# A change to a kernel

A Trainium2 kernel in raw Bass. Each change is traced through the code before it is run; then its result is given, and at the end why.

## The inputs

From the reference program:

~~~python
D_MODEL = 1024
BATCH = 1
SEQ = 256
DEPTH = 2
CONV_WIDTH = 512
CONV_GROUPS = 8
CONV_K = 3
MLA_HEADS = 8
MLA_Q_LORA = 256
MLA_KV_LORA = 128
MLA_NOPE = 64
MLA_ROPE = 32
MLA_V = 64
MLA_QK = MLA_NOPE + MLA_ROPE
ROPE_THETA = 10000.0
DIL_PATTERNS = ((128, 1), (512, 4), (2048, 16))
DIL_GROUPS = len(DIL_PATTERNS)
DIL_HEADS = 8
DIL_HEAD_DIM = 64
DIL_WIDTH = DIL_HEADS * DIL_HEAD_DIM
N_BRANCH = 3
Q_BLOCK = 128
EPS = 1e-6
SPLIT_SIZES = ((CONV_WIDTH,) * 4
               + (MLA_Q_LORA, MLA_KV_LORA, MLA_ROPE, MLA_HEADS * MLA_V)
               + (DIL_GROUPS * DIL_WIDTH,) * 3 + (DIL_WIDTH,)
               + (N_BRANCH * D_MODEL,))
SPLIT_POINTS = tuple(int(v) for v in np.cumsum(SPLIT_SIZES)[:-1])
N_IN = int(sum(SPLIT_SIZES))
DEPTH_2 = 1
CTX_LEN = 256
GRID_W = 64
HEAD_DIM = 64
GQA_HEADS = 8
GQA_KV_HEADS = 2
GQA_GROUP = GQA_HEADS // GQA_KV_HEADS
DIFF_HEADS = 4
DIFF_V_DIM = 2 * HEAD_DIM
MIX_WIDTH = GQA_HEADS * HEAD_DIM + DIFF_HEADS * DIFF_V_DIM
def setup_inputs(seed=0):
    out = dict(first_inputs(seed))
    for name, value in second_inputs(seed + 1).items():
        if name != "x":
            out[name + "_2"] = value
    return out
def setup_inputs(seed=0):
    import zlib
    import numpy as np
    out = dict(_drawn_inputs(seed))
    spreads = {}
    factors = {'conv_b': 3.55,
     'q_a_norm_g': 8.0,
     'kv_a_norm_g': 8.0,
     'mla_q_norm_g': 7.841,
     'mla_k_norm_g': 7.309,
     'dil_q_norm_g': 8.0,
     'dil_k_norm_g': 6.934,
     'g_attn_2': 4.295,
     'gqa_q_norm_2': 8.0,
     'gqa_k_norm_2': 8.0,
     'diff_subln_2': 22.935,
     'b_router_2': 42.808,
     'b_in_2': 52.11,
     'b_out_2': 64.0,
     'g_ffn_2': 7.562}
    for name, (base, spread) in spreads.items():
        noise = np.random.default_rng([zlib.crc32(name.encode()), seed]).standard_normal(out[name].shape)
        drawn = base * np.exp(spread * noise) if base else spread * noise
        out[name] = jnp.asarray(drawn.astype(out[name].dtype))
    for name, factor in factors.items():
        out[name] = (out[name] * factor).astype(out[name].dtype)
    return out
~~~

## The kernel

This version passes the check below. Parts that the changes do not touch are left out, as marked.

~~~python
from contextlib import ExitStack
import concourse.bass as bass
from concourse import mybir
F32 = mybir.dt.float32
F32R = mybir.dt.float32r
I32 = mybir.dt.int32
ALU = mybir.AluOpType
ACT = mybir.ActivationFunctionType
AX = mybir.AxisListType
P = 128
T = 256
TT = T // P
D = 1024
DC = D // P
LAYERS = 2
EPS = 1e-6
W = 512
HALF = 64
MQK, MROPE, MHEADS = 96, 32, 8
GROUPS, DHEADS = 3, 8
NEXP = 32
# ... lines 22 to 28 left out
MRING = 6
TILE = 8 * W
# ... lines 31 to 35 left out
ADAS = 4
STACK = 2 * ADAS
ADA_HEAD = [1, 5]
# ... lines 39 to 51 left out
PREP = len(UNITS)
# ... lines 53 to 73 left out
BANKS = 4
SHORT = [u for u, x in enumerate(UNITS) if x[0] in ("mq", "mkv")]
BANK = [BANKS + (SHORT.index(u) + 1) % 2 if u in SHORT else (u - sum(v < u for v in SHORT)) % BANKS
# ... lines 77 to 160 left out
BFLIPS = [("turn", u) for u in range(BFIRST)]
# ... lines 162 to 167 left out
PAIRS = NEXP // 2
PARKED, NPARK = PAIRS, 2
HELD = NPARK + 1
HELD_ONE = 25
# ... lines 172 to 191 left out
def build(nc, c_in, xT, ctxT, consts, layer_params, block_params, w_in, w_uq, w_ukv, w_out_a, w_out_b, w_out_c,
          w_o, w_ada, w_qkv, w_o2, e_in, eb_in, e_out, eb_out, out, sizes=None, debug=None):
    PER = sizes or CHAINED
    with ExitStack() as ctx:
        def sb(name, shape, dt=F32):
            return ctx.enter_context(nc.sbuf_tensor(name, shape, dt))
        def sem(name):
            return ctx.enter_context(nc.semaphore(name))
        with ExitStack() as before_block:
            def early(name, shape, dt):
                return before_block.enter_context(nc.sbuf_tensor(name, shape, dt))
# ... lines 203 to 209 left out
        ring = sb("ring", [P, MRING, TILE])
        held_last = sb("held_last", [P, TILE])
        cst = sb("cst", [P, NCP])
        ones = sb("ones", [P, P])[:]
# ... lines 214 to 216 left out
        mod = sb("mod", [P, 48, 2])
# ... lines 218 to 226 left out
        with ExitStack() as before_space:
            before_space.enter_context(nc.sbuf_tensor("before_latent", [P, LATENT_AT], F32))
            latent_r = before_space.enter_context(nc.sbuf_tensor("latent_r", [P, 2 * MHEADS, T], F32R))
        HC_AT = 9912
        with ExitStack() as before_space:
            before_space.enter_context(nc.sbuf_tensor("before_context", [P, HC_AT], F32))
# ... lines 233 to 298 left out
        bvarx = take(T)
        brsx = take(T)
# ... lines 301 to 329 left out
        xs = take(DC, P)
# ... lines 331 to 365 left out
        tok_var = take(TT)
        tok_root = take(TT)
        tok_rs = take(TT)
# ... lines 369 to 383 left out
        def b_(name, i=0, n=None):
            a, m = BP[name]
            return bpar[:, a + i:a + i + (n or m)]
        ident = c_("ident")
        spare = CP["cosm"][0]
        assert CP["dist"][0] + CP["dist"][1] >= spare + D + W
        bin_fold = cst[:, spare + D:spare + D + W]
        pieces = [cst[:, spare:spare + D]] + [space[:, a:a + D] for a in piece_at]
        bank = [ctx.enter_context(nc.psum_tensor(f"bank{i}", [P, W], F32)) for i in range(BANKS)]
        score = ctx.enter_context(nc.psum_tensor("score", [P, 2 * W], F32))
        flip = ctx.enter_context(nc.psum_tensor("flip", [P, W], F32))
        mixed = ctx.enter_context(nc.psum_tensor("mixed", [P, W], F32))
        loaded = sem("loaded")
# ... lines 397 to 402 stand in the diff
        x_loaded = [sem(f"x_loaded{i}") for i in range(2)]
        ones_ready = sem("ones_ready")
# ... lines 405 to 412 left out
        landed = [sem(f"landed{i}") for i in range(MRING)]
# ... lines 414 to 448 left out
        bvar = sem("bvar")
        broot = sem("broot")
        bh_ready = sem("bh_ready")
# ... lines 452 to 480 left out
        table_ready = sem("table_ready")
        mlanded = [sem(f"mlanded{i}") for i in range(MRING)]
# ... lines 483 to 488 stand in the diff
        act_turned = sem("act_turned")
        act_in = sem("act_in")
        sel_turned = sem("sel_turned")
        spread_in = sem("spread_in")
# ... lines 493 to 509 left out
        def bank_of(u):
            return bank[BANK[u]] if BANK[u] < BANKS else (mixed, score[:, W:2 * W])[BANK[u] - BANKS]
# ... lines 512 to 521 left out
        def ada_place(l, k):
            if l == 0 or k == 0 or k >= ADA_HEAD[l]:
# ... lines 524 to 531 left out
        def raw_part(l, k):
            tl, u = SPLIT[k // 4]
            if UNITS[u][0] == "merge":
                return ring[:, slot_of(l, tl), :].rearrange("p (c n) -> p c n", c=4)[:, :, (k % 4) * T:(k % 4 + 1) * T]
            n = LORA if k < 4 else W
            return ring[:, slot_of(l, tl), :].rearrange("p (c n) -> p c n", c=DC)[:, 2 * (k % 4):2 * (k % 4) + 2, 0:n]
# ... lines 538 to 553 left out
        def raw_quarter(i, q):
            return ring[:, BSLOT[BSPLIT[i]], :].rearrange("p (c n) -> p c n", c=DC)[:, 2 * q:2 * q + 2, :]
# ... lines 556 to 572 left out
        S_JOBS, S_SUB = 2, 2 + NBJ
        S_FINAL = S_SUB + 1
        F_MOE = len(BFLIPS)
        def tok_place(t, q):
            return ((flip[:, :], score[:, 0:W])[t], (score[:, W:2 * W], bank[BBANK[BQKV]][:, :])[t])[q]
# ... lines 578 to 584 left out
        def block_sync(sp):
# ... lines 586 to 588 left out
            def block_tile(tl):
# ... lines 590 to 594 left out
                sp.dma_start(ring[:, slot_, :].rearrange("p (c n) -> p c n", c=DC)[:, :, 0:width],
# ... lines 596 to 603 left out
            sp.dma_start(held_last[:], e_in[HELD_ONE].rearrange("(p j r) n -> p j (r n)", p=P, j=4)[:, 0, :]
                         ).then_inc(last_landed, 16)
            sp.wait_ge(unit_done, bdone(BLAST[0]))
# ... lines 607 to 619 stand in the diff
                    if j == 3:
                        sp.wait_ge(lin_done, m)
                    elif j == 5:
                        sp.wait_ge(eout_done, m)
# ... lines 624 to 630 stand in the diff
            sp.wait_ge(unit_done, bdone(BLAST[3]))
            block_tile(7)
# ... lines 633 to 635 left out
            for j in (1, 5):
                expert_tile(e_in[0], e_out[0], j)
# ... lines 638 to 641 left out
            for j in (3, 0):
                expert_tile(e_in[0], e_out[0], j)
# ... lines 644 to 650 left out
            for k in range(4):
                sp.dma_start(pieces[k], held[:, k * D:(k + 1) * D]).then_inc(parked, 16)
            sp.wait_ge(table_ready, 1)
            for j, last in ((4, BLAST[5]), (2, NBU - 1)):
                sp.wait_ge(unit_done, bdone(last))
                expert_tile(e_in[0], e_out[0], j)
            park_tile(1)
            with sp.Fori(1, PARKED) as e:
                expert(e, e)
            expert(PARKED + 1, PARKED, range(HELD))
            expert(PARKED, PARKED, range(HELD, MRING))
            expert(PARKED + 1, PARKED + 1, range(HELD, MRING))
# ... lines 663 to 670 stand in the diff
                with sp.Fori(0, n_jobs) as i:
                    e = sp.value_load(jobi[0:1, bass.ds(i, 1)], min_val=0, max_val=NEXP - 1)
                    expert(e, i + NEXP)
# ... lines 674 to 692 left out
        def block_tensor(pe):
# ... lines 694 to 700 left out
            def place(u):
                return bank[BBANK[u]], ring[:, BSLOT[BUNITS[u][1]], :].rearrange("p (c n) -> p c n", c=DC)
            pe.wait_ge(bsquared, 1)
            for c in range(DC):
                ins = pe.matmul(score[:, 0:T], ones, ctx_squares[:, c, :], start=c == 0, stop=c == DC - 1)
            ins.then_inc(scored, 1)
            def project(u, parts=(0, 1)):
# ... lines 708 to 722 left out
                for c in range(4 * parts[0], 4 * parts[-1] + 4):
                    if kind not in ("kb", "vb"):
                        n = 256 if kind == "ka" else W
                        if u in (0, BCTX):
                            pe.wait_ge(bh_ready, (DC if u else 0) + c + 1)
# ... lines 728 to 814 left out
            for j in range(NBJ + 1):
                if j < NBJ:
                    if j == 1:
                        pe.wait_ge(flip_free, FLIP0 + BFIRST + 1)
                    if j == NGQA:
                        last = max(f for f, x_ in enumerate(BFLIPS) if x_[0] == "turn")
                        pe.wait_ge(flip_free, FLIP0 + last + 2)
# ... lines 822 to 834 left out
            def idle(dst, n):
                for _ in range(n):
                    pe.matmul(dst, ones, ones, start=True, stop=True)
# ... lines 838 to 840 left out
            for i in range(2 * DIFFS):
                ins = pe.matmul(score[:, i * HALF:(i + 1) * HALF], hc[:, i // TT, (i % TT) * P:(i % TT + 1) * P],
                                ones[:, 0:HALF], start=True, stop=True)
# ... lines 844 to 847 left out
            idle(flip[:, 0:P], 4)
            pe.wait_ge(score_free, score_left(S_SUB + 1))
            for k in range(2):
                pe.wait_ge(diag_ready, k + 1)
                for i in range(4 * k, 4 * k + 4):
                    ins = pe.matmul(score[:, i * P:(i + 1) * P], ones, sub_diag[:, i, :], start=True, stop=True)
                ins.then_inc(spread_done, 1)
            def tokens(i):
# ... lines 856 to 863 left out
                for t in range(TT):
                    for c in (2 * i, 2 * i + 1):
                        at = (c % 4) * P
                        ins = pe.transpose(tok_place(t, c // 4)[:, at:at + P], x[:, c, t * P:(t + 1) * P], ident)
                ins.then_inc(x_turned, 1)
                if i == 2:
                    pe.matmul(base_place[:, 0:NEXP], ones, wr_sum, start=True, stop=True).then_inc(base_done, 1)
                for t in range(TT):
                    for c in (2 * i, 2 * i + 1):
                        ins = pe.matmul(mixed[:, t * NEXP:(t + 1) * NEXP], x[:, c, t * P:(t + 1) * P], wr_gain[:, c, :],
                                        start=c == 0 and t == 0, stop=c == DC - 1, skip_group_check=True)
# ... lines 875 to 881 left out
            for c in range(DC):
                ins = pe.matmul(gain_place[:, 0:2 * DC], b_("slide", 16 * (DC - 1 - c), P), spot[:, c, :], start=c == 0,
                                stop=c == DC - 1)
            ins.then_inc(gains_turned, 1)
            idle(bank[BBANK[NBU - 1]][:, 0:P], 8)
# ... lines 887 to 889 left out
            pe.matmul(mixed[:, 32:64], c_("before"), chosen[:, 1, :], start=True, stop=False)
            pe.matmul(mixed[:, 32:64], ones, chosen[:, 0, :], start=False, stop=True)
# ... lines 892 to 902 stand in the diff
                for i in range(4):
                    for t in range(TT):
                        ins = pe.matmul(dst[:, i * P:(i + 1) * P], hTM[:, t, (4 * q + i) * P:(4 * q + i + 1) * P],
# ... lines 906 to 912 stand in the diff
                        tile_ = held_last[:]
                    wk = tile_[:, (2 * r + which) * D:(2 * r + which + 1) * D]
                    if here and j == NPARK:
                        wk = pieces[2 * r + which]
                    for blk in range(2):
                        ins = pe.matmul(score[HALF * blk:HALF * blk + HALF, which * W:(which + 1) * W],
                                        xs[:, 2 * j + r, HALF * hh:HALF * hh + HALF], wk[:, blk * W:(blk + 1) * W],
                                        start=j == 0 and r == 0, stop=j == 3 and r == 1)
                    return ins
                pe.wait_ge(glu_free, m + 1)
                pe.wait_ge(lin_free, m + 1)
                for j in range(3):
                    if here and j < HELD:
                        pe.wait_ge(parked, 16 * (NPARK + 4))
                    elif last and j == 0:
                        pe.wait_ge(last_landed, 16)
                    else:
                        fewer = (behind and j < HELD) + (after and j == 0)
                        pe.wait_ge(mlanded[j], m * 16 + 16 - 16 * fewer)
                    for r in range(2):
                        for which in range(2):
                            ins = product(j, r, which)
                    ins.then_inc(mused, 1)
                    if j == 1:
                        pe.wait_ge(onehot_ready, biased)
                        for which in range(2):
# ... lines 939 to 947 stand in the diff
                pe.wait_ge(act_in, m + 2)
                pe.wait_ge(eout_free, m + 1)
                for half in range(2):
                    pe.wait_ge(mlanded[4 + half], m * 16 + 16)
                    for a in range(4):
                        for side in range(2):
                            blk = side if hh == 0 else 1 - side
                            ins = pe.matmul(mixed[HALF * side:HALF * side + HALF, :],
                                            actT[:, hh, a * P + HALF * half:a * P + HALF * half + HALF],
                                            ring[:, 4 + half, a * D + blk * W:a * D + (blk + 1) * W],
                                            start=half == 0 and a == 0, stop=half == 1 and a == 3)
                    ins.then_inc((mused, eout_done)[half], 1)
            def turn_act(m, hh):
                pe.wait_ge(act_ready, m + 1)
                for a in range(4):
                    ins = pe.transpose(glu_bank[:, a * P:(a + 1) * P], lin[:, hh, a::4], ident)
                ins.then_inc(act_turned, 1)
            def turn_sel(n):
                pe.wait_ge(selg_ready, n)
                for half in range(2):
                    for t in range(TT):
                        ins = pe.transpose(flip[:, half * T + t * P:half * T + (t + 1) * P],
                                           selg[:, t, half * P:(half + 1) * P], ident)
                ins.then_inc(sel_turned, 1)
            def scatter(chunks):
                for c in chunks:
                    ins = pe.matmul(bank[c // 2][:, (c % 2) * T:(c % 2 + 1) * T],
                                    ys[:, c // 4, (c % 4) * P:(c % 4 + 1) * P], spread[:, c // 4, :], start=False,
                                    stop=False, skip_group_check=True)
# ... lines 977 to 982 left out
            gather(0, flip)
# ... lines 984 to 986 left out
            for t in range(TT):
                ins = pe.matmul(mixed[0:NEXP, t * P:(t + 1) * P], gate[:, t, :], ident, start=True, stop=True)
            ins.then_inc(mixed_done, 1)
            def two_experts(i, first=False, here=False, behind=False, last=False, after=False, more=True):
                pe.wait_ge(rows_in, i * 2 + 2)
                pe.wait_ge(act_in, i * 2 + 1)
# ... lines 993 to 1013 stand in the diff
                expert_out(i * 2 + 1, 1)
            pe.wait_ge(bpar_loaded, 16 * (3 + FOLD))
            two_experts(0, first=True)
            with pe.Fori(1, PARKED // 2) as i:
                two_experts(i)
            two_experts(PARKED // 2, here=True)
            pe.wait_ge(table_ready, 2)
            n_jobs = pe.value_load(jobi[0:1, MAXJOBS:MAXJOBS + 1], min_val=0, max_val=MAXJOBS)
            with pe.Fori(PARKED // 2 + 1, HELD_ONE // 2) as i:
                two_experts(i, behind=True)
            two_experts(HELD_ONE // 2, behind=True, last=True)
            with pe.Fori(HELD_ONE // 2 + 1, PAIRS - 1) as i:
                two_experts(i, behind=True, after=True)
            two_experts(PAIRS - 1, behind=True, after=True, more=False)
            pe.wait_ge(eout_free, NEXP + 1)
            pe.wait_ge(last_rows, 1)
            pe.wait_ge(spread_in, PAIRS + 1)
            for i in range(DC // 2):
                scatter((2 * i, 2 * i + 1)).then_inc(sum_ready, 1)
            with pe.If(n_jobs > 0):
                with pe.Fori(0, n_jobs) as i:
                    pe.wait_ge(rows_in, i * 2 + 2 * PAIRS)
                    pe.wait_ge(sel_ready, i + PAIRS + 1)
                    gather(0, flip)
                    gather(1, lin_bank)
                    pe.wait_ge(rows_in, i * 2 + 2 * PAIRS + 2)
                    turn_sel(i + PAIRS + 1)
                    expert_in(i + NEXP, 0, i + PAIRS + 1, behind=True, after=True)
                    turn_act(i + NEXP, 0)
                    expert_out(i + NEXP, 0)
                    pe.wait_ge(spread_in, i + PAIRS + 2)
                    pe.wait_ge(eout_free, i + NEXP + 2)
                    scatter(range(DC)).then_inc(scattered, 1)
# ... lines 1047 to 1054 stand in the diff
                act.activation(brsx, bvarx, ACT.Sqrt).then_inc(broot, 1)
            for s, (dst, which) in enumerate(((h, 0), (hc, 1))):
                stream_root(s + 1, s)
                for c in range(DC):
                    act.wait_ge(bscaled, s * DC + c + 1)
                    act.activation(dst[:, c, :], dst[:, c, :], ACT.Identity,
                                   bias=mod[:, c, which:which + 1]).then_inc(bh_ready, 1)
            def evacuate_block(u):
                kind, _, who = BUNITS[u]
                b = bank[BBANK[u]]
                if kind in ("qa", "ka"):
# ... lines 1066 to 1072 left out
                    act.activation(rs, var, ACT.Sqrt).then_inc(brootu, 1)
# ... lines 1074 to 1079 left out
            def unturn(u):
# ... lines 1081 to 1083 left out
                v = flip[:, :].rearrange("p (a t) -> p a t", t=P)
# ... lines 1085 to 1141 left out
            act.wait_ge(bvar, 3)
            act.activation(sub_root, sub_var, ACT.Sqrt).then_inc(broot, 1)
# ... lines 1144 to 1151 left out
            act.activation(tok_root, tok_var, ACT.Sqrt).then_inc(tok_root_ready, 1)
            act.wait_ge(tok_rs_ready, 1)
            for q in range(2):
                for t in range(TT):
                    act.activation(hTM[:, t, :].rearrange("p (k a) -> p a k", k=DC)[:, q * HALF:(q + 1) * HALF, :],
                                   tok_place(t, q).rearrange("p (a k) -> p a k", k=DC), ACT.Copy,
                                   scale=tok_rs[:, t:t + 1]).then_inc(tok_in, 1)
# ... lines 1159 to 1164 left out
            def gathered(n, q):
                act.wait_ge(gathered_half, n)
                src = (flip[:, :], score[:, W:2 * W])[q]
                for i in range(4):
                    k = 4 * q + i
                    ins = act.activation(xs[:, k, :], src[:, i * P:(i + 1) * P], ACT.Identity, scale=places_[:, k:k + 1],
                                         bias=places_[:, DC + k:DC + k + 1])
                ins.then_inc(rows_in, 1)
            def sel_spread(n):
                act.wait_ge(sel_turned, n)
                act.activation(spread.rearrange("p a t -> p (a t)"), flip[:, :], ACT.Copy).then_inc(spread_in, 1)
            def tanh(m, hh):
                act.wait_ge(glu_free, m + 2)
                act.activation(tanh_g, glu, ACT.Tanh, scale=GLU_ALPHA / 2).then_inc(glu_tanh, 1)
            def turned_in(m, hh):
                act.wait_ge(act_turned, m + 1)
                act.activation(actT[:, hh, :], score[:, 0:W], ACT.Copy).then_inc(act_in, 1)
            act.sem_inc(act_in, 1)
            act.sem_inc(spread_in, 1)
# ... lines 1184 to 1186 left out
            with act.Fori(0, PAIRS - 1) as i:
# ... lines 1188 to 1196 left out
            sel_spread(PAIRS)
# ... lines 1198 to 1202 left out
            with act.If(n_jobs > 0):
                with act.Fori(0, n_jobs) as i:
                    gathered(i * 2 + 2 * PAIRS + 1, 0)
                    gathered(i * 2 + 2 * PAIRS + 2, 1)
                    sel_spread(i + PAIRS + 1)
                    tanh(i + NEXP, 0)
                    turned_in(i + NEXP, 0)
# ... lines 1210 to 1216 stand in the diff
            dve.wait_ge(bpar_loaded, 32)
            lv = b_("lam").rearrange("p (a n) -> p a n", a=4)
# ... lines 1219 to 1221 left out
            DONE_ADA = LAYERS * 4 * ADAS
            link(dve.tensor_tensor(mod[:, 0:DONE_ADA, :], mod[:, 0:DONE_ADA, :],
                                   to([P, DONE_ADA, 2], b_("b_ada", 0, DONE_ADA), 2), ALU.add))
            SH1, SC1, GT1, SH2, SC2, GT2 = (DC * i for i in range(6))
            def scaled(dst, src, s):
                link(dve.scalar_tensor_tensor(out=gs[:, 0, :], in0=mod[:, SC1:SC1 + DC, s], scalar=1.0,
                                              in1=b_("g_attn"), op0=ALU.add, op1=ALU.mult))
                dve.wait_ge(scored, SCORE0 + s + 1)
                at = (1 - s) * W
                dve.tensor_scalar(bvarx, score[:, at:at + T], 1.0 / D, EPS, ALU.mult, ALU.add).then_inc(score_free, 1)
                dve.wait_ge(score_free, SCORE0 + s + 2)
                dve.sem_inc(bvar, 1)
                dve.wait_ge(broot, s + 1)
                link(dve.reciprocal(brsx, brsx))
                for c in range(DC):
                    dve.scalar_tensor_tensor(out=dst[:, c, :], in0=src[:, c, :], scalar=gs[:, 0, c:c + 1], in1=brsx,
# ... lines 1238 to 1252 left out
            def evacuate_block(u):
# ... lines 1254 to 1263 left out
                if kind in ("qa", "ka"):
# ... lines 1265 to 1269 left out
                    dve.tensor_scalar(var[:, 0:a], ssum[:, 0:a], 1.0 / HALF, EPS, ALU.mult, ALU.add).then_inc(bvaru, 1)
# ... lines 1271 to 1354 left out
            dve.tensor_scalar(sub_var, score[:, 0:W:HALF], 1.0 / P, EPS, ALU.mult, ALU.add).then_inc(score_free, 1)
            dve.wait_ge(score_free, SCORE0 + S_SUB + 2)
            dve.sem_inc(bvar, 1)
            dve.wait_ge(broot, 3)
# ... lines 1359 to 1402 left out
            dve.tensor_scalar(tok_var, tok_ssq, 1.0 / D, EPS, ALU.mult, ALU.add).then_inc(tok_var_ready, 1)
            dve.wait_ge(tok_root_ready, 1)
            dve.reciprocal(tok_rs, tok_root).then_inc(tok_rs_ready, 1)
# ... lines 1406 to 1478 left out
            link(dve.tensor_tensor(jt2, jt, to(jshape, c_("expert")), ALU.mult))
# ... lines 1480 to 1486 left out
            def activate(m, hh):
                dve.wait_ge(glu_done, m + 1)
                dve.tensor_scalar(glu, score[:, 0:W], GLU_LIMIT, None, ALU.min).then_inc(glu_free, 1)
# ... lines 1490 to 1498 left out
            def expert_rows(m, hh, both=True):
                dve.wait_ge(eout_done, m + 1)
                ins = dve.tensor_copy(ys[0:HALF, hh, :], mixed[0:HALF, :])
                if both:
                    ins = dve.tensor_copy(ys[HALF:P, 1 - hh, :], mixed[HALF:P, :])
                ins.then_inc(eout_free, 1)
            def two_experts(i, last=False):
                activate(i * 2, 0)
                if not last:
# ... lines 1508 to 1511 left out
                expert_rows(i * 2 + 1, 1, both=not last)
# ... lines 1513 to 1516 left out
            with dve.Fori(1, PAIRS - 1) as i:
# ... lines 1518 to 1522 left out
            base[0] = (PAIRS - 1) * PER["pair"] + mark
            steps[0] = 0
            masks_of(PAIRS - 1)
            two_experts(PAIRS - 1, last=True)
            assert steps[0] == PER["pair"], steps[0]
            mark2 = mark + PAIRS * PER["pair"] + 1
            with dve.If(n_jobs > 0):
                dve.wait_ge(sum_ready, DC // 2)
                steps[0], base[0] = 0, mark + PAIRS * PER["pair"]
                link(dve.memset(selg, 0.0))
                with dve.Fori(0, n_jobs) as i:
# ... lines 1534 to 1550 left out
            for c in range(DC):
                if c % 2 == 0:
                    dve.wait_ge(sum_ready, c // 2 + 1)
                ins = dve.scalar_tensor_tensor(out=x[:, c, :], in0=bank[c // 2][:, (c % 2) * T:(c % 2 + 1) * T],
                                               scalar=mod[:, GT2 + c, 0:1], in1=x[:, c, :], op0=ALU.mult, op1=ALU.add)
# ... lines 1556 to 1567 stand in the diff
        def columns(weights, a, n):
            return weights[:, a:a + n].rearrange("(c p) n -> p c n", p=P)
        @block.sync
        def _(sp):
# ... lines 1572 to 1588 left out
            def slot(n):
                return ring[:, slot_of(layer_now[0], n), :].rearrange("p (c n) -> p c n", c=DC)
            for l in range(LAYERS):
# ... lines 1592 to 1596 left out
                def ada_half(n, l):
                    if n >= ADA_HEAD[l]:
                        sp.wait_ge(ada_done, l * STACK + (n if n > ADA_HEAD[l] else 1))
                    elif l:
# ... lines 1601 to 1607 stand in the diff
                for n, a in enumerate(starts):
                    if l and n == 0:
# ... lines 1610 to 1613 left out
                    tile(l, n, slot(n)[:, :, 0:width], columns(wl, a, width))
                    if n == 0 and l == 0:
# ... lines 1616 to 1622 stand in the diff
                wol = w_o[bass.ds(l, 1)].rearrange("a k n -> (a k) n")
                for n in range(2):
                    tile(l, 25 + n, slot(25 + n), columns(wol, n * W, W))
                if l + 1 < LAYERS:
                    layer_now[0] = l + 1
                    tile(l + 1, 0, slot(0)[:, :, 0:LORA],
# ... lines 1629 to 1635 stand in the diff
                sp.dma_start(out, x[:]).then_inc(stored, 16)
                sp.wait_ge(stored, 16)
# ... lines 1638 to 1640 left out
        def _(pe):
# ... lines 1642 to 1645 left out
            def unit(l, u):
# ... lines 1647 to 1659 left out
                else:
# ... lines 1661 to 1668 left out
                    for i in range(2):
                        m = slice(i * P, (i + 1) * P)
                        for c in range(4):
                            for y_, w_ in ((y_hi, hi), (y_lo, hi), (y_hi, lo)):
                                ins = pe.matmul(b[:, i * T:(i + 1) * T], w_[:, c, m], y_[br][:, c, :],
                                                start=c == 0 and i == 0 and y_ is y_hi and w_ is hi,
# ... lines 1675 to 1681 stand in the diff
                k = QUARTER[u] + q
                if q == 0:
                    bank_left(l, u)
# ... lines 1685 to 1689 left out
                for who in range(2):
# ... lines 1691 to 1699 left out
                    else:
                        for half in range(2):
                            m = (2 * who + half) * P
                            for i in range(2):
                                c = 2 * q + i
                                for x_, w_ in ((h_hi, w_hi), (h_lo, w_hi), (h_hi, w_lo)):
                                    ins = pe.matmul(b[:, half * T:(half + 1) * T], w_[:, k % PARTS, i, m:m + P],
                                                    x_[:, c, :],
                                                    start=c == 0 and half == 0 and x_ is h_hi and w_ is w_hi,
                                                    stop=c == DC - 1 and w_ is w_lo, skip_group_check=True)
# ... lines 1710 to 1713 left out
            def turn(l, u):
# ... lines 1715 to 1727 left out
                for i, (m, blk) in enumerate(blocks):
                    ins = pe.transpose(flip[0:m, i * P:(i + 1) * P], blk, ident)
# ... lines 1730 to 1752 left out
            def values(l, j):
# ... lines 1754 to 1767 left out
                for r, blocks in enumerate(ROUNDS[j]):
                    pe.wait_ge(flip_free, l * NTR + first_flip(j) + r + 2)
                    pt = turned[:, (FIRST_ROUND[j] + r) % 2, :]
                    for i, (w, c) in enumerate(blocks):
                        half = slice(HALF * w, HALF * w + HALF)
                        if job[0] == "mla":
                            a = (0, P, P)[c]
                            v = mv[:, (0, 0, 1)[c], (hd + w) * HALF:(hd + w + 1) * HALF]
                            first, last = c < 2, c != 1
                        else:
# ... lines 1778 to 1780 left out
                            first, last = c == 0, c == 3
# ... lines 1782 to 1795 left out
            for l in range(LAYERS):
# ... lines 1797 to 1816 left out
                last = max(u for u in range(PREP) if BANK[u] == BANKS + 1)
                pe.wait_ge(free_of(last), freed(l, last))
                pe.wait_ge(rows_ready, l + 1)
                for j in range(NJ + 1):
# ... lines 1821 to 1826 left out
                    if j == 0:
                        last = max(u for u in range(PREP) if BANK[u] == BANKS)
                        pe.wait_ge(free_of(last), freed(l, last))
# ... lines 1830 to 1842 left out
        def _(act):
# ... lines 1844 to 1856 left out
            def root(l, u):
                act.wait_ge(var_ready, l * NG + MEAN_OF[u] + 1)
                act.activation(rs, var, ACT.Sqrt).then_inc(rs_ready, 1)
# ... lines 1860 to 1933 left out
            def unflip_probs(l, j, r):
# ... lines 1935 to 1939 left out
                act.activation(turned[:, rr % 2, 0:n], flip[:, 0:n], ACT.Copy).then_inc(flip_free, 1)
# ... lines 1941 to 1986 left out
            for l in range(LAYERS):
                layer_now[0] = l
                act.wait_ge(score_free, l * NS + 2)
                act.activation(rsx, varx, ACT.Sqrt).then_inc(rsx_ready, 1)
# ... lines 1991 to 1993 left out
                for u in range(PREP):
# ... lines 1995 to 2005 left out
                    if ADA_AFTER[l].get(GROUP_END.get(u)) == STACK - 1:
                        act.wait_ge(ada_done, (l + 1) * STACK)
                        act.activation(modrow, score[:, T:2 * T], ACT.Copy).then_inc(rows_ready, 1)
# ... lines 2009 to 2030 left out
                act.activation(stat[:, 0, 15:16], ones[:, 0:1], ACT.Sqrt)
# ... lines 2032 to 2044 left out
        def _(pool):
# ... lines 2046 to 2079 left out
            if debug != "layers":
                tl = BSPLIT[1]
                for q in range(4):
                    pool.wait_ge(bhi_done, 4 + q + 1)
                    pool.tensor_tensor(low_of(tl)[:, 2 * q:2 * q + 2, :], raw_quarter(1, q),
                                       high_of(tl)[:, 2 * q:2 * q + 2, :], ALU.subtract).then_inc(values_low, 1)
        @block.vector
        def _(dve):
            steps = [0]
            base = [0]
            def link(ins):
# ... lines 2091 to 2093 left out
            dve.memset(ones, 1.0).then_inc(ones_ready, 1)
# ... lines 2095 to 2111 left out
            def mean(dst, src, n):
                return dve.tensor_scalar(dst, src, 1.0 / n, EPS, ALU.mult, ALU.add)
            def heads(v, n):
                return v.rearrange("p (a b) -> p a b", b=n)
            def rotate(v, cos, sin, n):
                a = v.shape[1]
                r0 = rope[:, 0, 0:a * n].rearrange("p (a two n) -> p a two n", a=a, two=2)
                r1 = rope[:, 1, 0:a * n].rearrange("p (a two n) -> p a two n", a=a, two=2)
# ... lines 2120 to 2130 left out
            def gained_tables():
                dve.wait_ge(bpar_loaded, 32)
                for kind, name in (("qa", "gqa_q"), ("ka", "gqa_k")):
                    cos, sin = gained[kind]
                    g = b_(name)
# ... lines 2136 to 2313 left out
            for l in range(LAYERS):
# ... lines 2315 to 2318 left out
                dve.tensor_scalar(varx, score[:, W:W + T], 1.0 / D, EPS, ALU.mult, ALU.add).then_inc(score_free, 1)
# ... lines 2320 to 2361 left out
def constants():
# ... lines 2363 to 2390 left out
    out["expert"] = np.broadcast_to(np.tile(np.arange(NEXP), 3), (P, 96))
# ... lines 2392 to 2453 left out
~~~

## The check

Each version is built for the chip and then run in the instruction-level simulator with its race detector on. The run must end, and the outputs must be finite and agree with the reference within bounds. A version can fail by a data race, a semaphore race, a deadlock, NaN or inf, wrong values, a read of memory that it has not written, or a refusal by the build. The simulator fills memory that was never written with NaN and refuses most reads of bytes that still belong to an earlier tile.

## Change 1, to the kernel above

~~~diff
--- before.py
+++ after.py
@@ -397,6 +397,7 @@
         par_loaded = sem("par_loaded")
         uq_loaded = sem("uq_loaded")
         ada_landed = sem("ada_landed")
+        border_landed = [sem(f"border_landed{i}") for i in range(ADA_HEAD[1])]
         ada_done = sem("ada_done")
         par_ready = sem("par_ready")
         c_loaded = sem("c_loaded")
@@ -483,6 +484,10 @@
         parked = sem("parked")
         last_landed = sem("last_landed")
         last_rows = sem("last_rows")
+        root_turned = sem("root_turned")
+        final_diag = sem("final_diag")
+        roots_spread = sem("roots_spread")
+        half_landed = sem("half_landed")
         mused = sem("mused")
         gathered_half = sem("gathered_half")
         rows_in = sem("rows_in")
@@ -607,13 +612,18 @@
             block_tile(4)
             sp.wait_ge(unit_done, bdone(BLAST[2]))
             block_tile(6)
-            def expert_tile(we, wo, j):
+            def expert_tile(we, wo, j, halves=False):
+                if j == 3 and halves:
+                    two = we.rearrange("(p j r) n -> p j r n", p=P, j=4)
+                    sp.dma_start(ring[:, 3, 0:2 * D], two[:, 3, 0, :]).then_inc(half_landed, 16)
+                    sp.dma_start(ring[:, 3, 2 * D:4 * D], two[:, 3, 1, :]).then_inc(mlanded[3], 16)
+                    return
                 if j < 4:
                     src = we.rearrange("(p j r) n -> p j (r n)", p=P, j=4)[:, j, :]
                 else:
                     src = wo.rearrange("(b p a) n -> p b (a n)", p=P, b=2)[:, j - 4, :]
                 sp.dma_start(ring[:, j, :], src).then_inc(mlanded[j], 16)
-            def expert(e, m, tiles=range(MRING)):
+            def expert(e, m, tiles=range(MRING), halves=False):
                 we = e_in[bass.ds(e, 1)].rearrange("a k n -> (a k) n")
                 wo = e_out[bass.ds(e, 1)].rearrange("a k n -> (a k) n")
                 for j in tiles:
@@ -624,7 +634,7 @@
                     else:
                         sp.wait_ge(mused, m * 4 + (0, 1, 2, 3, 3)[j] + 1)
                     sp.sem_inc(asked, 1)
-                    expert_tile(we, wo, j)
+                    expert_tile(we, wo, j, halves)
             def park_tile(j):
                 sp.dma_start(park[:, j, :], e_in[PARKED].rearrange("(p j r) n -> p j (r n)", p=P, j=4)[:, j, :]
                              ).then_inc(parked, 16)
@@ -663,8 +673,9 @@
             with sp.Fori(PARKED + 2, HELD_ONE) as e:
                 expert(e, e)
             expert(HELD_ONE, HELD_ONE, range(1, MRING))
-            with sp.Fori(HELD_ONE + 1, NEXP) as e:
+            with sp.Fori(HELD_ONE + 1, NEXP - 1) as e:
                 expert(e, e)
+            expert(NEXP - 1, NEXP - 1, halves=True)
             sp.wait_ge(table_ready, 2)
             n_jobs = sp.value_load(jobi[0:1, MAXJOBS:MAXJOBS + 1], min_val=0, max_val=MAXJOBS)
             with sp.If(n_jobs > 0):
@@ -892,11 +903,12 @@
             pe.matmul(mixed[:, 64:96], ones, chosen[:, 0, :], start=True, stop=False)
             pe.matmul(mixed[:, 64:96], ones, chosen[:, 1, :], start=False, stop=True).then_inc(mixed_done, 1)
             idle(bank[BBANK[NBU - 1]][:, 0:P], 6)
-            def bias_out():
+            def bias_ready():
                 pe.wait_ge(mixed_free, MIXED0 + M_END + 1)
                 for b in range(BANKS):
                     pe.wait_ge(bank_free[b], bfreed(NBU - BANKS + b))
-                for c in range(DC):
+            def bias_out(chunks):
+                for c in chunks:
                     pe.matmul(bank[c // 2][:, (c % 2) * T:(c % 2 + 1) * T], bout[0:NEXP, c * P:(c + 1) * P],
                               gateT[0:NEXP, :], start=c % 2 == 0, stop=False, skip_group_check=True)
             def gather(q, dst):
@@ -906,7 +918,7 @@
                                         sel[:, t, :], start=t == 0, stop=t == TT - 1)
                 ins.then_inc(gathered_half, 1)
             glu_bank, lin_bank = score[:, 0:W], score[:, W:2 * W]
-            def expert_in(m, hh, biased, here=False, behind=False, last=False, after=False):
+            def expert_in(m, hh, biased, here=False, behind=False, last=False, after=False, halves=False):
                 def product(j, r, which):
                     tile_ = park[:, j, :] if here and j < NPARK else ring[:, j, :]
                     if last and j == 0:
@@ -939,9 +951,15 @@
                             for blk in range(2):
                                 pe.matmul(score[HALF * blk:HALF * blk + HALF, which * W:(which + 1) * W],
                                           onehot[:, hh, 2 * which + blk, :], bin_fold, start=False, stop=False)
+                if halves:
+                    pe.wait_ge(spread_in, PAIRS + 1)
+                    idle(flip[:, 0:P], 4)
+                    pe.wait_ge(half_landed, 16)
+                    for which in range(2):
+                        product(3, 0, which)
                 pe.wait_ge(mlanded[3], m * 16 + 16)
                 for which in range(2):
-                    for r in range(2):
+                    for r in range(1 if halves else 0, 2):
                         ins = product(3, r, which)
                     ins.then_inc((glu_done, lin_done)[which], 1)
             def expert_out(m, hh):
@@ -993,21 +1011,29 @@
                 expert_in(i * 2, 0, i + 1, here, behind, after=after)
                 pe.wait_ge(eout_free, i * 2 + 1)
                 if first:
-                    bias_out()
+                    bias_ready()
+                    bias_out(range(0, 5))
+                    turn_act(i * 2, 0)
+                    bias_out(range(5, DC))
+                    expert_out(i * 2, 0)
+                    turn_sel(i + 1)
                 else:
                     pe.wait_ge(spread_in, i + 1)
                     scatter(range(0, 6))
-                turn_act(i * 2, 0)
-                if not first:
+                    turn_act(i * 2, 0)
                     scatter(range(6, DC))
-                turn_sel(i + 1)
-                expert_out(i * 2, 0)
-                expert_in(i * 2 + 1, 1, i + 1, behind=here or behind, last=last, after=after)
+                    turn_sel(i + 1)
+                    expert_out(i * 2, 0)
+                expert_in(i * 2 + 1, 1, i + 1, behind=here or behind, last=last, after=after, halves=not more)
                 if more:
                     pe.wait_ge(spread_in, i + 2)
                     pe.wait_ge(sel_ready, i + 2)
                     gather(0, flip)
+                else:
+                    idle(flip[:, 0:P], 11)
                 turn_act(i * 2 + 1, 1)
+                if not more:
+                    idle(flip[:, 0:P], 5)
                 if more:
                     pe.wait_ge(lin_free, i * 2 + 3)
                     gather(1, lin_bank)
@@ -1047,8 +1073,14 @@
             for c in range(DC):
                 if c % 2 == 0:
                     pe.wait_ge(bsquared, 3 + c // 2)
-                ins = pe.matmul(score[:, 0:T], ones, h[:, c, :], start=c == 0, stop=c == DC - 1)
+                for t in range(TT):
+                    ins = pe.matmul(score[:, t * HALF:(t + 1) * HALF], h[:, c, t * P:(t + 1) * P], ones[:, 0:HALF],
+                                    start=c == 0 and t == 0, stop=c == DC - 1, skip_group_check=True)
             ins.then_inc(scored, 1)
+            for t in range(TT):
+                pe.wait_ge(final_diag, t + 1)
+                ins = pe.matmul(score[:, W + t * P:W + (t + 1) * P], ones, xs[:, t, :], start=True, stop=True)
+            ins.then_inc(roots_spread, 1)
         def block_scalar(act):
             def stream_root(n, s):
                 act.wait_ge(bvar, n)
@@ -1210,7 +1242,8 @@
             for i in range(DC // 2):
                 act.wait_ge(x_ready, i + 1)
                 act.activation(h[:, 2 * i:2 * i + 2, :], x[:, 2 * i:2 * i + 2, :], ACT.Square).then_inc(bsquared, 1)
-            stream_root(4, S_FINAL)
+            act.wait_ge(bvar, 4)
+            act.activation(tok_root, tok_var, ACT.Sqrt).then_inc(broot, 1)
         def block_vector(dve, link, steps, base):
             def to(shape, v, axis=1):
                 return v.unsqueeze(axis).broadcast_to(shape)
@@ -1556,12 +1589,15 @@
                 if c % 2 == 1:
                     ins.then_inc(x_ready, 1)
             dve.wait_ge(scored, SCORE0 + S_FINAL + 1)
-            dve.tensor_scalar(bvarx, score[:, 0:T], 1.0 / D, EPS, ALU.mult, ALU.add).then_inc(bvar, 1)
+            dve.tensor_scalar(tok_var, score[:, 0:TT * HALF:HALF], 1.0 / D, EPS, ALU.mult, ALU.add).then_inc(bvar, 1)
             dve.wait_ge(broot, 4)
-            dve.reciprocal(brsx, brsx).then_inc(bh_ready, 1)
-            dve.wait_ge(bh_ready, 2 * DC + 1)
+            dve.reciprocal(tok_rs, tok_root).then_inc(root_turned, 1)
+            dve.wait_ge(root_turned, 1)
+            for t in range(TT):
+                dve.tensor_scalar(xs[:, t, :], ident, tok_rs[:, t:t + 1], None, ALU.mult).then_inc(final_diag, 1)
+            dve.wait_ge(roots_spread, 1)
             for c in range(DC):
-                ins = dve.scalar_tensor_tensor(out=h[:, c, :], in0=x[:, c, :], scalar=b_("g_final", c, 1), in1=brsx,
+                ins = dve.scalar_tensor_tensor(out=h[:, c, :], in0=x[:, c, :], scalar=b_("g_final", c, 1), in1=score[:, W:W + T],
                                                op0=ALU.mult, op1=ALU.mult)
                 if c % 2 == 1:
                     ins.then_inc(final_ready, 1)
@@ -1601,7 +1637,7 @@
                         sp.wait_ge(free_of(MERGED - 1), freed(l - 1, MERGED - 1))
                     sp.sem_inc(asked, 1)
                     sp.dma_start(ada_place(l, n), w_ada[:, bass.ds(l * 4 * W + n * T, T)].rearrange("(c p) n -> p c n", p=P)
-                                 ).then_inc(ada_landed, 16)
+                                 ).then_inc(border_landed[n] if l and n < ADA_HEAD[l] else ada_landed, 16)
                 def latent_weights(l):
                     sp.dma_start(w_uq_sb, w_uq[bass.ds(l, 1)].rearrange("a (c p) n -> p (a c) n", p=P)).then_inc(uq_loaded, 16)
                     sp.dma_start(w_ukv_sb, w_ukv[bass.ds(l, 1)].rearrange("a p n -> p (a n)")).then_inc(uq_loaded, 16)
@@ -1616,7 +1652,8 @@
                         ada_half(0, 0)
                     if n == 1 and l == 0:
                         sp.dma_start(cst[:], consts).then_inc(loaded, 16)
-                        latent_weights(0)
+                    if n == 1:
+                        latent_weights(l)
                 for b, wb in enumerate((w_out_a, w_out_b, w_out_c)):
                     tile(l, 22 + b, ring[:, slot_of(l, 22 + b), :].rearrange("p (c n) -> p c n", c=4),
                          wb[bass.ds(l, 1)].rearrange("a (c p) n -> p (a c) n", p=P))
@@ -1629,7 +1666,6 @@
                          columns(w_in[bass.ds(l + 1, 1)].rearrange("a k n -> (a k) n"), COL_LORA, LORA))
                     for k in range(ADA_HEAD[l + 1]):
                         ada_half(k, l + 1)
-                    latent_weights(l + 1)
             if debug == "layers":
                 for b in range(BANKS):
                     sp.wait_ge(bank_free[b], LAYERS * PER_BANK + 1)
@@ -1675,7 +1711,10 @@
                                                 stop=c == 3 and w_ is lo, skip_group_check=True)
                 ins.then_inc(unit_done, 1)
             def ada_unit(l, k):
-                pe.wait_ge(ada_landed, l * (32 * ADAS) + 16 * max(k + 1, ADA_HEAD[l]))
+                if l and k < ADA_HEAD[l]:
+                    pe.wait_ge(border_landed[k], 16)
+                else:
+                    pe.wait_ge(ada_landed, l * (32 * ADAS) + 16 * (k + 1 - (ADA_HEAD[l] if l else 0)))
                 ada_rows(pe, score[:, T:2 * T], ada_place(l, k), (0, 1), k, STACK).then_inc(ada_done, 1)
             def quarter(l, u, q):
                 kind = UNITS[u][0]
~~~

### Trace

**Step 1. The hunks in order.**
- Semaphores: new `border_landed[0..4]`, `root_turned`, `final_diag`, `roots_spread`, `half_landed`.
- `expert_tile`/`expert`: with `halves`, slot 3 of `ring` arrives as two DMAs. The last `Fori` ends at `NEXP - 1`, followed by `expert(31, 31, halves=True)`.
- `bias_out` is split into `bias_ready` and `bias_out(chunks)`.
- `expert_in`: with `halves`, a wait on `spread_in`, four idle matmuls into `flip`, a wait on `half_landed`, then the r=0 products.
- `two_experts`: the first pair has `expert_out` before `turn_sel`; the last pair gets idles into `flip`.
- Final norm: sums in `score[:, 0:128]` with tokens on partitions, roots in `tok_*`, diagonals in `xs`, spread into `score[:, W:W+T]`.
- `ada_half`/`ada_unit`: layer 1's first five halves count on `border_landed`.
- `latent_weights(1)` moves from the end of layer 0 to n == 1 of layer 1.

**Step 2. The half tile's layout.** One row of `e_in` holds 2·D = 2048 elements, because TILE = 4096 = r(2)·n. With j=3, r=0 lands in `ring[:, 3, 0:2048]` and r=1 in 2048:4096. `product` reads `(2 * r + which) * D`, so r=0 reads 0:2048 and r=1 reads 2048:4096. The first half signals `half_landed` and the second `mlanded[3]`. Since `mlanded[3]` still gets 16 for expert 31, `m * 16 + 16` = 512 is reached once per tile, as are later jobs' values. Each half has its own semaphore, so neither DMA's partial counts can satisfy the other's wait. Both are issued after `lin_done` ≥ 31, so expert 30's reads of slot 3 are over. The trips are 26..30 and then 31, so none is lost or repeated.

**Step 3. Order inside `expert_in(31)`.** The r=0 products run for both `which`, then r=1 for `which` 0 (`glu_done`), then r=1 for `which` 1 (`lin_done`). `start` occurs only at j=0, r=0; `stop` only at j=3, r=1. Each bank's sum receives the same terms. `ins` is assigned, because `range(1, 2)` has one trip.

**Step 4. Can `pe.wait_ge(spread_in, PAIRS + 1)` hang?** It needs 17: one initial `act.sem_inc` plus sixteen `sel_spread`. The sixteenth waits for `sel_turned` ≥ 16, which `turn_sel(16)` supplies earlier in this same `two_experts(15)`. A hang would need ScalarE to do `tanh(31, 1)` first, which wants `glu_free` from this very expert. ScalarE's loop and the lines around `sel_spread(PAIRS)` are partly left out. In the passing code `more` trips wait on `spread_in` after the odd `expert_in` has already signalled, so they do not decide the order. The printed `sel_spread(PAIRS)` stands after the loop with nine unseen lines before it and five after, which leaves room for expert 31's `tanh` on the later side. No printed line shows a cycle.

**Step 5. Idles into `flip`.** The last reader of `flip` in the pair is `sel_spread(16)`. `spread_in` fires when that read completes, and the first idle follows the wait. The 11 and 5 later idles follow on the same TensorE queue. Jobs rewrite `flip` with `gather(0, flip)` and start=True. No stale sum can be read.

**Step 6. First pair.** Chunks 0..4 open banks 0, 1 and 2 (start at even c). Chunk 5 adds into the other half of bank 2 with start False, where the bits are clear, so it overwrites. Chunks 6 and 7 use bank 3. `turn_act` touches only `score`.

Does `expert_out` before `turn_sel(1)` hang? It waits on `act_in` ≥ 2, from `turned_in(0, 0)`, which needs `act_turned` 1, already issued. That would stall only if ScalarE ran `sel_spread(1)` ahead of `turned_in(0, 0)`; those loop lines are left out, while TensorE's usual order (act first, then sel) suits the opposite. `flip` was freed by `rows_in` ≥ 2 at the top. `eout_free` ≥ 1 was waited on before too.

**Step 7. Final sums.** `h[:, c, tP:(t+1)P]` is stationary and `ones[:, 0:64]` moving, so column block t holds, per token partition, the sum over channels. The first start clears the bits of `score` bank 0. Is t=1 at c=0 wrong without start? The Trainium skill's PSUM page states that a matmul without `first_mm` overwrites where the bit is clear. Only columns 0:64 were set by t=0, so 64:128 is overwritten and later chunks add. The slice `0:128:64` gives two columns, matching `tok_var` [P, 2].

**Step 8. The root chain.** VectorE writes `tok_var` with `bvar` → 4. ScalarE waits for 4, writes `tok_root`, `broot` → 4. VectorE waits, writes `tok_rs`, and waits on `root_turned` before using it as a scalar pointer. That explicit wait is one of the cures that the skill's VectorE page names for a stale same-engine read after a write. The earlier use of the `tok_*` bytes ended before `broot` 4 through ScalarE's in-order queue. The removed `bh_ready` increment served only the removed wait; TensorE's printed waits end at 16.

**Step 9. `xs` and the spread.** Writing `xs` needs the experts' reads finished: VectorE waited on `scored`, raised by TensorE after them, and `rows_in` ordered ScalarE's earlier writes before those reads. TensorE waits on `final_diag` 1 and 2. `ones.T @ diag` puts rs of token t·128+j on every partition at column W+t·128+j. The second start clears bits, not the first block's data. Bank `W:2W`'s earlier readers (VectorE's lin, ScalarE's gathers) precede `final_diag` in VectorE order or by `rows_in`. The final multiply has one PSUM input, `in1`, which is legal, and follows `roots_spread`. `h` is overwritten after `scored`, so TensorE's reads are done.

**Step 10. `ada_landed` counts.** Layer 0 adds 8·16 = 128. Layer 1 adds 16 each for n = 5, 6, 7. The unit's wait at k=5 is 128 + 16·1 = 144; at k=7 it is 176, the total. Is n=5 in flight with another? It waits on `ada_done` ≥ 9; n=6 on 14, n=7 on 15, so one at a time. Units 0..4 each wait for their own semaphore at 16. Unit 0 may now end before halves 1..4 land, releasing half 5. `ada_place` sends k = 0 and k ≥ 5 down a branch apart from 1..4; its body is left out, but reuse of unit 0's place is covered by `ada_done` 9.

**Step 11. `latent_weights(1)`.** It now comes after tile(1, 1), later than before, so layer 0's readers are still covered by the earlier `free_of(MERGED - 1)` wait. The number of `uq_loaded` increments is unchanged. Could TensorE want them while the sync queue waits for TensorE? Layer 0 issues them at the same n, and tile 1 needs only a slot from layer 0. The waits inside `tile` are left out.

**Step 12. Weighing.** No fault follows from a printed line. The riskiest new access is `idle(flip[:, 0:P], 4)` in the middle of expert 31, closed by `pe.wait_ge(spread_in, PAIRS + 1)`; the residual risk is a hang through ScalarE's unseen order. The forecast is a pass.

Verdict before the run: it passes the check (chance of passing: 86 in 100).

### Result

The version passed the check. It also gave the right result on a Trainium2 chip.

## Why change 1 passed

A near version was refused by the build:

~~~text
AssertionError: tensor_scalar on nc.gpsimd: op0=pow and op1=bypass must each be one of bypass, add, subtract, mult, max, min, is_equal, is_gt, is_ge, is_le, is_lt, the Pool engine's TENSOR_SCALAR op set (neuron-cc: NCC_IXCG966 "Instruction engine check failed (Pool)"; a bit-vector op pair is a Vector-engine-only form there, NCC_IBIR766). not_equal and the bit-vector ops run on nc.vector.tensor_scalar; divide, pow, mod and abs_max on neither engine's tensor_scalar
  line 2449, in kernel: build(nc, *args, out)
  line 2041, in build: @block.gpsimd
  line 2084, in _: pool.tensor_scalar(brsx, bvarx, -0.5, None, ALU.pow).then_inc(bh_ready, 1)
~~~

From that version to this one (the hunks that bear on the fault; 14 others are left out):

~~~diff
--- before.py
+++ after.py
@@ -1048,6 +1074,12 @@
                 if c % 2 == 0:
                     pe.wait_ge(bsquared, 3 + c // 2)
-                ins = pe.matmul(score[:, 0:T], ones, h[:, c, :], start=c == 0, stop=c == DC - 1)
+                for t in range(TT):
+                    ins = pe.matmul(score[:, t * HALF:(t + 1) * HALF], h[:, c, t * P:(t + 1) * P], ones[:, 0:HALF],
+                                    start=c == 0 and t == 0, stop=c == DC - 1, skip_group_check=True)
             ins.then_inc(scored, 1)
+            for t in range(TT):
+                pe.wait_ge(final_diag, t + 1)
+                ins = pe.matmul(score[:, W + t * P:W + (t + 1) * P], ones, xs[:, t, :], start=True, stop=True)
+            ins.then_inc(roots_spread, 1)
         def block_scalar(act):
             def stream_root(n, s):
@@ -1211,4 +1243,6 @@
                 act.wait_ge(x_ready, i + 1)
                 act.activation(h[:, 2 * i:2 * i + 2, :], x[:, 2 * i:2 * i + 2, :], ACT.Square).then_inc(bsquared, 1)
+            act.wait_ge(bvar, 4)
+            act.activation(tok_root, tok_var, ACT.Sqrt).then_inc(broot, 1)
         def block_vector(dve, link, steps, base):
             def to(shape, v, axis=1):
@@ -1556,8 +1590,13 @@
                     ins.then_inc(x_ready, 1)
             dve.wait_ge(scored, SCORE0 + S_FINAL + 1)
-            dve.tensor_scalar(bvarx, score[:, 0:T], 1.0 / D, EPS, ALU.mult, ALU.add).then_inc(bvar, 1)
-            dve.wait_ge(bh_ready, 2 * DC + 1)
+            dve.tensor_scalar(tok_var, score[:, 0:TT * HALF:HALF], 1.0 / D, EPS, ALU.mult, ALU.add).then_inc(bvar, 1)
+            dve.wait_ge(broot, 4)
+            dve.reciprocal(tok_rs, tok_root).then_inc(root_turned, 1)
+            dve.wait_ge(root_turned, 1)
+            for t in range(TT):
+                dve.tensor_scalar(xs[:, t, :], ident, tok_rs[:, t:t + 1], None, ALU.mult).then_inc(final_diag, 1)
+            dve.wait_ge(roots_spread, 1)
             for c in range(DC):
-                ins = dve.scalar_tensor_tensor(out=h[:, c, :], in0=x[:, c, :], scalar=b_("g_final", c, 1), in1=brsx,
+                ins = dve.scalar_tensor_tensor(out=h[:, c, :], in0=x[:, c, :], scalar=b_("g_final", c, 1), in1=score[:, W:W + T],
                                                op0=ALU.mult, op1=ALU.mult)
                 if c % 2 == 1:
@@ -2081,6 +2123,4 @@
                     pool.tensor_tensor(low_of(tl)[:, 2 * q:2 * q + 2, :], raw_quarter(1, q),
                                        high_of(tl)[:, 2 * q:2 * q + 2, :], ALU.subtract).then_inc(values_low, 1)
-                pool.wait_ge(bvar, 4)
-                pool.tensor_scalar(brsx, bvarx, -0.5, None, ALU.pow).then_inc(bh_ready, 1)
         @block.vector
         def _(dve):
~~~

The place shown to break is the inverse root of the final norm. The near version computed it on Pool with `pool.tensor_scalar(brsx, bvarx, -0.5, None, ALU.pow)`, and the build stopped there. The message states the rule: `pow` is outside the Pool engine's tensor_scalar op set, and neither engine's tensor_scalar takes it. Nothing else in the near version was run.

This version takes the root as `act.activation(tok_root, tok_var, ACT.Sqrt)` and then `dve.reciprocal(tok_rs, tok_root)`. The added tensor_scalar uses `ALU.mult`, and the variance keeps `ALU.mult, ALU.add`, as in the kernel before.

The new path also needs order and layout. `dve.wait_ge(broot, 4)` orders the root before the reciprocal. `dve.wait_ge(root_turned, 1)` covers the same-engine read of `tok_rs` as a pointer scalar, which the Trainium skill's VectorE page says can be stale without a wait. `start=c == 0 and t == 0` clears the bank's bits once, so the second token block overwrites at c = 0 and adds later; the PSUM page gives that rule. `dve.wait_ge(roots_spread, 1)` precedes the read of `score[:, W:W + T]`, the multiply's only PSUM input.

The trace in hindsight. Steps 7 to 9 carry the verdict on the final norm: one `start` for columns 0:128, two strided columns into `tok_var`, `bvar` and `broot` reaching 4, and waits on `final_diag` 1 and 2. Step 8 did not ask whether each operator is legal on its engine, which is where the near version fell. Its clause on `tok_*` reuse cites `broot` 4, though `tok_var` is rewritten before that wait; the earlier `dve.wait_ge(tok_root_ready, 1)` covers that.

Steps 4, 6, 10 and 11 rested partly on left-out lines: ScalarE's loop, the body of `ada_place`, and the waits inside `tile`. The pass settles the doubted hangs of steps 4, 6 and 11 for this program; the chip run agrees.

To carry over. When a root or reciprocal moves between engines, check each operator against what that engine's instruction accepts; then check the wait before a result is read as a pointer scalar on the same engine.
